# A change to a kernel

A Trainium2 kernel in Tile. Each change is traced through the code before it is run; then its result is given, and at the end why.

## The inputs

From the reference program:

~~~python
D_MODEL = 1024
BATCH = 1
SEQ = 256
DEPTH = 1
RET_HEADS = 8
RET_DK = 64
RET_DV = 128
RET_CHUNK = 128
DIFF_HEADS = 8
DIFF_DK = 64
DIFF_DV = 2 * DIFF_DK
Q_BLOCK = 128
EPS = 1e-6
RET_QK = RET_HEADS * RET_DK
RET_V = RET_HEADS * RET_DV
DIFF_QK = DIFF_HEADS * 2 * DIFF_DK
DIFF_V = DIFF_HEADS * DIFF_DV
IN_SPLITS = (RET_QK, RET_QK, RET_V, RET_V, DIFF_QK, DIFF_QK, DIFF_V, DIFF_V, D_MODEL, D_MODEL)
N_IN = 2 * RET_QK + 2 * RET_V + 2 * DIFF_QK + 2 * DIFF_V + 2 * D_MODEL
DEPTH_2 = 2
N_A = DEPTH_2 // 2
N_B = DEPTH_2 - N_A
N_HEADS = 16
HEAD_DIM = D_MODEL // N_HEADS
D_FF = 2816
CONV_WIDTH = 31
RMS_EPS = 1e-6
LN_EPS = 1e-5
HALF_STEP = 0.5
_drawn_inputs = setup_inputs
def setup_inputs(seed=0):
    out = dict(first_inputs(seed))
    for name, value in second_inputs(seed + 1).items():
        if name != "x":
            out[name + "_2"] = value
    return out
def setup_inputs(seed=0):
    import zlib
    import numpy as np
    out = dict(_drawn_inputs(seed))
    spreads = {}
    factors = {'ret_norm_g': 8.0,
     'diff_q_norm_g': 8.0,
     'diff_k_norm_g': 8.0,
     'diff_lq1': 200.0,
     'diff_lk1': 46.352,
     'diff_lq2': 8.0,
     'diff_lk2': 8.0,
     'diff_sub_norm_g': 8.0,
     'ffn1_norm_2': 5.305,
     'mix_norm_2': 4.666,
     'ffn2_norm_2': 6.256,
     'conv_b_pw1_2': 32.222,
     'conv_b_dw_2': 22.959,
     'conv_ln_g_2': 19.764,
     'conv_ln_b_2': 39.9,
     'conv_b_pw2_2': 28.198,
     'kv_norm_2': 18.5,
     'final_norm_2': 25.778}
    for name, (base, spread) in spreads.items():
        noise = np.random.default_rng([zlib.crc32(name.encode()), seed]).standard_normal(out[name].shape)
        drawn = base * np.exp(spread * noise) if base else spread * noise
        out[name] = __import__('jax').numpy.asarray(drawn.astype(out[name].dtype))
    for name, factor in factors.items():
        out[name] = (out[name] * factor).astype(out[name].dtype)
    return out
~~~

## The kernel

This version passes the check below. Parts that the changes do not touch are left out, as marked.

~~~python
from contextlib import ExitStack
import numpy as np
import concourse.bass as bass
import concourse.tile as tile
from concourse import mybir
F32 = mybir.dt.float32
F32R = mybir.dt.float32r
AF = mybir.ActivationFunctionType
ALU = mybir.AluOpType
AX = mybir.AxisListType
P = 128
S = 256
D = 1024
KD = D // P
DFF = 2816
KF = DFF // P
FSPLIT = (0, 8, 15, 22)
TAPS = 31
PAD = TAPS - 1
EPS = 1e-6
LN_EPS = 1e-5
# ... lines 22 to 27 stand in the diff
    ("b_pw1", 16), ("b_dw", 8), ("ln_g", 8), ("ln_b", 8), ("b_pw2", 8), ("w_dw", 8 * TAPS),
]
PCOL = {}
NPC = 0
# ... lines 32 to 38 stand in the diff
    CCOL[_n] = (NCC, _w)
    NCC += _w
class Weights:
    def __init__(self, nc, raw, hi, lo, order, ahead_dma, ahead_split):
        self.nc, self.raw, self.hi, self.lo = nc, raw, hi, lo
        self.order = order
        self.ad, self.asp = ahead_dma, ahead_split
        self.raws, self.pairs = [], []
        self.pos = 0
    def _dma(self, i):
        ap = self.order[i]
        n = ap.shape[1] * ap.shape[2]
        t = self.raw.tile([P, SLOT], F32, tag="wraw", name=f"wraw{i}")
        self.nc.sync.dma_start(out=t[:, :n], in_=ap.rearrange("p a b -> p (a b)"))
        self.raws.append(t)
    def _split(self, i):
        ap = self.order[i]
        n = ap.shape[1] * ap.shape[2]
        r = self.raws[i]
        h = self.hi.tile([P, SLOT], F32R, tag="whi", name=f"whi{i}")
        l = self.lo.tile([P, SLOT], F32R, tag="wlo", name=f"wlo{i}")
        self.nc.scalar.activation(h[:, :n], r[:, :n], AF.Copy)
        self.nc.vector.tensor_tensor(l[:, :n], r[:, :n], h.bitcast(F32)[:, :n], op=ALU.subtract)
        self.raws[i] = None
        sh = dict(a=ap.shape[1])
        self.pairs.append((
            h[:, :n].rearrange("p (a b) -> p a b", **sh), l[:, :n].rearrange("p (a b) -> p a b", **sh)
        ))
    def fill(self):
        last = len(self.order)
        while len(self.pairs) < min(self.pos + self.asp, last):
            while len(self.raws) < min(len(self.pairs) + self.ad, last):
                self._dma(len(self.raws))
            self._split(len(self.pairs))
        while len(self.raws) < min(len(self.pairs) + self.ad, last):
            self._dma(len(self.raws))
    def fill1(self):
        while len(self.raws) < 3:
            self._dma(len(self.raws))
        self._split(0)
    def next(self):
        self.fill()
        w = self.pairs[self.pos]
        self.pairs[self.pos] = None
        self.pos += 1
        return w
class Rows:
    def __init__(self, gens=()):
        self.q = list(gens)
    def add(self, g):
        self.q.append(g)
    def tick(self):
        for g in list(self.q):
            try:
                next(g)
            except StopIteration:
                self.q.remove(g)
    def drain(self):
        while self.q:
            self.tick()
def block_kernel(tc, A, out, taps=None):
    nc = tc.nc
    taps = taps or {}
    es = ExitStack()
    with es:
        body(es, tc, nc, A, out, taps)
def body(es, tc, nc, A, out, taps):
    PSUM = bass.MemoryType.PSUM
    const = es.enter_context(tc.tile_pool(name="const", bufs=1))
    rawp = es.enter_context(tc.tile_pool(name="rawp", bufs=5))
    hip = es.enter_context(tc.tile_pool(name="hip", bufs=5))
    lop = es.enter_context(tc.tile_pool(name="lop", bufs=5))
    xp = es.enter_context(tc.tile_pool(name="xp", bufs=1))
    small = es.enter_context(tc.tile_pool(name="small", bufs=2))
    plin = es.enter_context(tc.tile_pool(name="plin", bufs=3, space=PSUM))
    psc = es.enter_context(tc.tile_pool(name="psc", bufs=2, space=PSUM))
    pat = es.enter_context(tc.tile_pool(name="pat", bufs=2, space=PSUM))
    psm = es.enter_context(tc.tile_pool(name="psm", bufs=1, space=PSUM))
    es.enter_context(tc.manual_schedule())
    def tap(name, t, shape):
        if name in taps:
            nc.sync.dma_start(out=taps[name], in_=t)
    w_in = A["w_in"]
    order = []
# ... lines 123 to 135 left out
    def ffn_order(nm, l):
        o = []
        for f in range(KF):
            o += [A[nm + "g"][l, f], A[nm + "u"][l, f]]
        for n in range(KD):
            o += [A[nm + "d"][l, n][:, a:b, :] for a, b in zip(FSPLIT, FSPLIT[1:])]
        return o
    order += ffn_order("f1", 0)
    for c in range(KD):
        order += [A["w_p1"][c], A["w_p1"][8 + c]]
    order += [A["w_p2"][c] for c in range(KD)]
# ... lines 147 to 159 stand in the diff
    nc.scalar.dma_start(out=prm, in_=A["params"])
# ... lines 161 to 168 stand in the diff
    def cc(name):
        o, n = CCOL[name]
        return cst[:, o:o + n]
    ident = cc("ident")
    ones = const.tile([P, P], F32, name="ones")
    nc.vector.memset(ones, 1.0)
    epst = const.tile([P, 2], F32, name="epst")
    nc.vector.memset(epst[:, 0:1], EPS)
    nc.vector.memset(epst[:, 1:2], LN_EPS)
# ... lines 178 to 184 left out
    ident_r = const.tile([P, P], F32R, name="ident_r")
    def mm(o, l, r, start, stop, **kw):
        nc.tensor.matmul(o, l, r, start=start, stop=stop, **kw)
    def mm3(o, wh, wl, xh, xl, start, stop, **kw):
        mm(o, wh, xh, start, False, **kw)
        mm(o, wh, xl, False, False, **kw)
        mm(o, wl, xh, False, stop, **kw)
    def split(dst_hi, dst_lo, src):
        nc.scalar.activation(dst_hi, src, AF.Copy)
        nc.vector.tensor_tensor(dst_lo, src, dst_hi.bitcast(F32), op=ALU.subtract)
# ... lines 195 to 204 stand in the diff
            self.x = [newx(t) for t, _, _ in targets]
# ... lines 206 to 219 stand in the diff
            elif k < KD - 1:
                sq = small.tile([P, S], F32, tag="nsq", name="nsq")
                nc.gpsimd.tensor_tensor(sq, h[k], h[k], op=ALU.mult)
                nc.gpsimd.tensor_tensor(self.acc, self.acc, sq, op=ALU.add)
# ... lines 224 to 231 stand in the diff
            nc.scalar.activation(self.R, ss[:, 0:S], AF.Sqrt, scale=1.0 / D, bias=epst[:, 0:1])
            nc.vector.reciprocal(self.R, self.R)
            self.R2 = self.R[:, None, :].to_broadcast([P, 2, S])
        def tokens(self):
            rt = pat.tile([P, 512], F32, tag="at", name="rt")
            for t in range(2):
                mm(rt[:, t:t + 1], self.R[:, t * P:(t + 1) * P], ident[:, 0:1], True, True)
# ... lines 239 to 272 stand in the diff
        return ps.rearrange("p (a b) -> p a b", a=2)
# ... lines 274 to 280 stand in the diff
                    ts = slice(t * P, (t + 1) * P)
                    mm3(ps[t], xh[k][:, ts], xl[k][:, ts], wh[:, j, :], wl[:, j, :],
                        k == 0, k == KD - 1)
            bg.tick()
        for t in range(2):
            nc.scalar.activation(dst[:, t, half_i * 512:(half_i + 1) * 512], ps[t], AF.Copy,
                                 scale=rtok[:, t:t + 1])
    def rsqrt_rows(ss, G, scale, pool):
        r = pool.tile([G, S], F32, tag="rr", name="rr")
        nc.scalar.activation(r, ss, AF.Sqrt, scale=scale, bias=epst[0:G, 0:1])
# ... lines 291 to 293 left out
        split(rh, rl, r)
        return rh, rl
    b1 = ExitStack()
    s8 = b1.enter_context(tc.tile_pool(name="s8", bufs=8))
    at1 = b1.enter_context(tc.tile_pool(name="at1", bufs=1))
    at2 = b1.enter_context(tc.tile_pool(name="at2", bufs=2))
    def big(name, dt=F32):
        return s8.tile([P, KD, S], dt, tag="s8", name=name)
# ... lines 302 to 314 stand in the diff
        for hd in range(8):
            nc.scalar.activation(idh[:, hd, :], ident, AF.Copy, scale=2.0 ** -(hd + 1))
        sel32 = s8.tile([32, 32, 64], F32R, tag="s8", name="sel32")
        nc.scalar.activation(sel32, ident[0:32, 0:32][:, :, None].to_broadcast([32, 32, 64]), AF.Copy)
        lam = at1.tile([P, 4], F32, name="lam")
        prod = at1.tile([P, 2], F32, name="prod")
        nc.vector.tensor_tensor(prod[:, 0:1], pc("lq1"), pc("lk1"), op=ALU.mult)
        nc.vector.tensor_tensor(prod[:, 1:2], pc("lq2"), pc("lk2"), op=ALU.mult)
        lps = pat.tile([P, 512], F32, tag="at", name="lps")
# ... lines 324 to 330 left out
        sg0 = PCOL["sub_g"]
        nc.vector.tensor_scalar(subg, prm[:, sg0:sg0 + 8], 1.0 - LAM_INIT, None, op0=ALU.mult)
        return decay, dist_r, idh, sel32, lam, qg, subg
    qd, kd = big("qd"), big("kd")
    first = True
    for side, dst in enumerate((qd, kd)):
        for c in range(0, 8, 2):
# ... lines 338 to 343 stand in the diff
            else:
                lin2(ps, xh, xl)
            nc.vector.tensor_tensor(dst[:, c:c + 2, :], two(ps), n0.R2, op=ALU.mult)
            for j in range(2):
                sq = at2.tile([P, S], F32, tag="sq", name="sq")
                nc.gpsimd.tensor_tensor(sq, dst[:, c + j, :], dst[:, c + j, :], op=ALU.mult)
                def stat(sq=sq, g=side * 16 + 2 * (c + j)):
                    yield
# ... lines 352 to 354 left out
        if side == 0:
            decay, dist_r, idh, sel32, lam, qg, subg = setup()
# ... lines 357 to 359 left out
    ctx = {}
# ... lines 361 to 366 left out
    def dhead(hd):
        rh, rl = ctx["rows"]
        bc = pat.tile([P, 512], F32, tag="at", name="bc")
        for side in range(2):
# ... lines 371 to 374 left out
        for side, (dst, g) in enumerate(((qd, qg[:, 0:1]), (kd, pc("k_g")))):
# ... lines 376 to 379 left out
        sc = [psc.tile([P, 512], F32, tag="sc", name="sc") for _ in range(2)]
        for j in range(2):
            pr = slice(64 * j, 64 * j + 64)
# ... lines 383 to 388 left out
        for j in range(2):
            for t in range(2):
                cs = slice(0, 256) if t == 0 else slice(256, 384)
# ... lines 392 to 398 left out
        at = at2.tile([P, 384], F32, tag="a", name="a")
        for t in range(2):
            cs = slice(0, 256) if t == 0 else slice(256, 384)
# ... lines 402 to 406 left out
        tp = pat.tile([P, 512], F32, tag="at", name="tp")
# ... lines 408 to 413 left out
        pv = pat.tile([P, 512], F32, tag="at", name="pv")
# ... lines 415 to 421 left out
        for hd in range(8):
# ... lines 423 to 439 left out
    for hf in range(2):
# ... lines 441 to 448 left out
    for hf in range(2):
        linv(xh, xl, hf, vr, n0.rtok, 4)
    bg.drain()
    orr = big("orr")
    def rhead(hd):
        pr = slice(64 * (hd % 2), 64 * (hd % 2) + 64)
        c = hd // 2
        sc = psc.tile([P, 512], F32, tag="sc", name="sc")
# ... lines 457 to 459 left out
        wt = at2.tile([P, 384], F32, tag="a", name="wt")
# ... lines 461 to 463 left out
        pv = pat.tile([P, 512], F32, tag="at", name="pv")
# ... lines 465 to 469 left out
    def head_stats(src, ss):
        for hd in range(8):
            sq = at2.tile([P, S], F32, tag="sq", name="sq")
# ... lines 473 to 477 left out
        for hd in range(8):
            bc = pat.tile([P, 512], F32, tag="at", name="bc")
# ... lines 480 to 495 left out
    ssd2 = psm.tile([P, 512], F32, tag="sm", name="ssd2")
# ... lines 497 to 501 left out
        for hd in range(8):
# ... lines 503 to 505 left out
    bg.drain()
# ... lines 507 to 513 left out
    bg.drain()
    ssr = psm.tile([P, 512], F32, tag="sm", name="ssr")
# ... lines 516 to 522 left out
    bg.drain()
# ... lines 524 to 528 left out
        ps = lint()
        lin2(ps, odhs, odls)
        nc.vector.tensor_tensor(m[:, c:c + 2, :], two(ps), mgd[:, c:c + 2, :], op=ALU.mult)
    bg.drain()
    orhs, orls = [orh[:, k, :] for k in range(8)], [orl[:, k, :] for k in range(8)]
    mh, ml = big("mh", F32R), big("ml", F32R)
    for c in range(0, 8, 2):
        ps = lint()
        lin2(ps, orhs, orls)
        t = at2.tile([P, 2, S], F32, tag="pt", name="gt")
        nc.vector.tensor_tensor(t, two(ps), mgr[:, c:c + 2, :], op=ALU.mult)
        nc.vector.tensor_tensor(t, t, m[:, c:c + 2, :], op=ALU.add)
# ... lines 541 to 661 stand in the diff
    ffn(n3, n4.chunk)
    for k in range(KD):
# ... lines 664 to 674 stand in the diff
    n5 = Norm([("x", "mixn", 8)])
    ffn(n4, n5.chunk)
    for k in range(KD):
        tap(f"l1f1_{k}", h[k], None)
# ... lines 679 to 783 stand in the diff
        o, n = CCOL[name]
        c[:, o:o + n] = a.reshape(P, n)
    p = np.arange(P)[:, None]
    put("ident", np.eye(P, dtype=np.float32))
    k = np.arange(S)[None, :]
    dist = P + p - k
    dist = np.where(dist >= 0, -dist.astype(np.float64), -(2.0 ** 110))
    put("dist", np.concatenate([dist, dist[:, P:]], 1))
# ... lines 792 to 798 stand in the diff
    for hd in range(8):
        rel = n - p
        dec[:, hd] = np.where(rel >= 0, np.exp(np.maximum(rel, 0) * lg[hd]), 0.0) * 0.125
    put("decay", dec)
    return c
def _lay(w):
    k, n = w.shape[-2:]
    lead = w.shape[:-2]
# ... lines 807 to 814 left out
def layout(inp):
    g = {k: np.asarray(v) for k, v in inp.items()}
    A = {}
# ... lines 818 to 835 left out
    prm = np.zeros((P, NPC), np.float32)
    def put(name, a):
        prm[:a.shape[0], PCOL[name]:PCOL[name] + a.shape[1]] = a
# ... lines 839 to 872 left out
~~~

## The check

Each version is built for the chip and then run in the instruction-level simulator with its race detector on. The run must end, and the outputs must be finite and agree with the reference within bounds. A version can fail by a data race, a semaphore race, a deadlock, NaN or inf, wrong values, a read of memory that it has not written, or a refusal by the build. The simulator fills memory that was never written with NaN and refuses most reads of bytes that still belong to an earlier tile. Tile gives a tile its slot at its first write; tiles of one tag take their slots in the order in which the code first writes them, while other ready work may be reordered; a deadlock over slots is found when the kernel is built. The race detector takes semaphore waits and drains, with what follows from them, as order. Queue order serves between TensorE's matmuls and transposes, except in the row-tile case below; on another engine it does not order a compute instruction's write after an earlier compute instruction's read, whatever the distance. It also counts as data races, when nothing orders them, two engines on one PSUM bank and 32-partition quadrant, reads included; two matmuls from different row tiles of one tiling mode into one bank and quadrant; and two Pool instructions in which different Q7 cores both read or both write the same 16 partitions, the cores being counted from each operand's start partition. A wait on an engine's compute instruction covers its earlier compute instructions. Most reads of SBUF or PSUM bytes last written under another tensor's name are refused, padding included.

## Change 1, to the kernel above

~~~diff
--- before.py
+++ after.py
@@ -22,6 +22,11 @@
 NEG = -1.0e30
 LAM_INIT = 0.2
 SLOT = KD * P
+CV_PE = (0, 0, 0, 0, 4, 25, 25, 25)
+CV_POOL = (13, 13, 13, 13, 13, 4, 4, 4)
+CV_EARLY = 60
+CV_RATE = 3
+AD, ASP = 5, 4
 _PCOLS = [
     ("norm_g", 8), ("ret_g", 8), ("sub_g", 8), ("q_g", 1), ("k_g", 1), ("lq1", 1), ("lk1", 1),
     ("lq2", 1), ("lk2", 1), ("f1n", 16), ("mixn", 16), ("f2n", 16), ("kvn", 8), ("finn", 8),
@@ -32,7 +37,7 @@
 for _n, _w in _PCOLS:
     PCOL[_n] = NPC
     NPC += _w
-_CCOLS = [("ident", 128), ("dist", 384), ("tri", 128), ("smask", 384), ("decay", 8 * 256)]
+_CCOLS = [("ident", 128), ("dist", 384), ("tri", 128), ("smask", 256), ("decay", 8 * 256)]
 CCOL = {}
 NCC = 0
 for _n, _w in _CCOLS:
@@ -147,13 +152,11 @@
     order += ffn_order("f2", 0)
     order += [A["w_k"][c] for c in range(KD)]
     order += ffn_order("f1", 1)
-    order += [A["w_q"][c] for c in range(4)]
-    order += [A["w_v"][c] for c in range(4)]
-    order += [A["w_q"][c] for c in range(4, 8)]
-    order += [A["w_v"][c] for c in range(4, 8)]
+    order += [A["w_q"][c] for c in range(KD)]
+    order += [A["w_v"][c] for c in range(KD)]
     order += [A["w_ao"][c] for c in range(KD)]
     order += ffn_order("f2", 1)
-    W = Weights(nc, rawp, hip, lop, order, 5, 4)
+    W = Weights(nc, rawp, hip, lop, order, AD, ASP)
     h_all = xp.tile([P, KD, S], F32, name="h_all")
     h = [h_all[:, k, :] for k in range(KD)]
     prm = const.tile([P, NPC], F32, name="prm")
@@ -161,8 +164,8 @@
     nc.sync.dma_start(out=h_all[:, 0:2, :], in_=A["x"][:, 0:2, :])
     W._dma(0)
     nc.sync.dma_start(out=h_all[:, 2:8, :], in_=A["x"][:, 2:8, :])
-    cst = const.tile([P, 1024], F32, name="cst")
-    nc.gpsimd.dma_start(out=cst, in_=A["consts"][:, 0:1024])
+    cst = const.tile([P, 896], F32, name="cst")
+    nc.gpsimd.dma_start(out=cst, in_=A["consts"][:, 0:896])
     def pc(name, j=0):
         c = PCOL[name] + j
         return prm[:, c:c + 1]
@@ -195,10 +198,17 @@
     xpool = {"x": xp}
     def newx(tag):
         xp = xpool[tag]
-        return (
-            [xp.tile([P, S], F32R, tag=f"{tag}h{k}", name=f"{tag}h{k}") for k in range(KD)],
-            [xp.tile([P, S], F32R, tag=f"{tag}l{k}", name=f"{tag}l{k}") for k in range(KD)],
-        )
+        th = xp.tile([P, KD, S], F32R, tag=f"{tag}h", name=f"{tag}h")
+        tl = xp.tile([P, KD, S], F32R, tag=f"{tag}l", name=f"{tag}l")
+        return [th[:, k, :] for k in range(KD)], [tl[:, k, :] for k in range(KD)], th, tl
+    ev = Rows()
+    def post(g):
+        next(g)
+        ev.add(g)
+    def wnext():
+        w = W.next()
+        ev.tick()
+        return w
     class Norm:
         def __init__(self, targets, stats=True):
             self.targets = targets
@@ -206,14 +216,17 @@
             self.stats = stats
             self.acc = None
         def chunk(self, k):
-            for (tag, gn, gj), (xh, xl) in zip(self.targets, self.x):
-                g = pc(gn, gj + k)
-                nc.scalar.activation(xh[k], h[k], AF.Copy, scale=g)
+            post(self._chunk(k))
+        def _chunk(self, k):
+            for (tag, gn, gj), (xh, xl, _, _) in zip(self.targets, self.x):
+                nc.scalar.activation(xh[k], h[k], AF.Copy, scale=pc(gn, gj + k))
+            self._sums(k)
+            yield
+            for (tag, gn, gj), (xh, xl, _, _) in zip(self.targets, self.x):
                 nc.vector.scalar_tensor_tensor(
-                    out=xl[k], in0=h[k], scalar=g, in1=xh[k].bitcast(F32),
+                    out=xl[k], in0=h[k], scalar=pc(gn, gj + k), in1=xh[k].bitcast(F32),
                     op0=ALU.mult, op1=ALU.subtract)
-            if not self.stats:
-                return
+        def _sums(self, k):
             if k == 0:
                 self.acc = small.tile([P, S], F32, tag="nacc", name="nacc")
                 nc.gpsimd.tensor_tensor(self.acc, h[k], h[k], op=ALU.mult)
@@ -224,8 +237,9 @@
             else:
                 self.sq = small.tile([P, S], F32, tag="nsq7", name="nsq7")
                 nc.scalar.activation(self.sq, h[k], AF.Square)
+        def sums(self):
+            nc.vector.tensor_tensor(self.acc, self.acc, self.sq, op=ALU.add)
         def finish(self):
-            nc.vector.tensor_tensor(self.acc, self.acc, self.sq, op=ALU.add)
             ss = psm.tile([P, 512], F32, tag="sm", name="ss")
             mm(ss[:, 0:S], ones, self.acc, True, True)
             self.R = small.tile([P, S], F32, tag="R", name="R")
@@ -239,34 +253,38 @@
             self.rtok = const.tile([P, 2], F32, tag="rtok", name="rtok")
             nc.vector.tensor_copy(self.rtok, rt[:, 0:2])
     bg = Rows()
-    def lin1(ps, xh, xl, kn=KD):
-        wh, wl = W.next()
-        for k in range(kn):
-            mm3(ps, wh[:, k, :], wl[:, k, :], xh[k], xl[k], k == 0, k == kn - 1)
-        bg.tick()
-    def lin2(ps, xh, xl, late=False, mid=None):
+    def lin2(ps, xh, xl, late=False, hook=None):
         if late:
-            ws = [W.next(), W.next()]
-            for c in range(2):
-                wh, wl = ws[c]
-                for k in range(KD - 1):
+            ws = [wnext(), wnext()]
+            for k in range(KD):
+                for c in range(2):
+                    wh, wl = ws[c]
                     mm3(ps[:, c * S:(c + 1) * S], wh[:, k, :], wl[:, k, :], xh[k], xl[k],
-                        c == 0 and k == 0, False)
-            if mid is not None:
-                mid()
-            k = KD - 1
-            for c in range(2):
-                wh, wl = ws[c]
-                mm3(ps[:, c * S:(c + 1) * S], wh[:, k, :], wl[:, k, :], xh[k], xl[k], False, c == 1)
+                        c == 0 and k == 0, c == 1 and k == KD - 1)
             bg.tick()
             bg.tick()
         else:
             for c in range(2):
-                wh, wl = W.next()
+                wh, wl = wnext()
                 for k in range(KD):
                     mm3(ps[:, c * S:(c + 1) * S], wh[:, k, :], wl[:, k, :], xh[k], xl[k],
                         c == 0 and k == 0, c == 1 and k == KD - 1)
+                if c == 0 and hook is not None:
+                    hook()
                 bg.tick()
+    def pairs(xh, xl, n, evac, norm=None):
+        held = []
+        for i in range(n):
+            ps = lint()
+            def hook():
+                norm.finish()
+                post(evac(0, held.pop()))
+            lin2(ps, xh, xl, late=(i == 0), hook=hook if held else None)
+            if i == 0 and norm is not None:
+                held.append(ps)
+                norm.sums()
+            else:
+                post(evac(i, ps))
     def lint():
         return plin.tile([P, 512], F32, tag="lin", name="lin")
     def two(ps):
@@ -274,7 +292,7 @@
     def linv(xh, xl, half_i, dst, rtok, tiles):
         ps = [lint(), lint()]
         for kq in range(tiles):
-            wh, wl = W.next()
+            wh, wl = wnext()
             for j in range(2):
                 k = kq * 2 + j
                 for t in range(2):
@@ -302,13 +320,14 @@
     n0 = Norm([("x", "norm_g", 0)])
     for k in range(KD):
         n0.chunk(k)
+        ev.drain()
         if k == 1:
             W.fill1()
-    xh, xl = n0.x[0]
+    xh, xl, _, _ = n0.x[0]
     def setup():
         nc.scalar.activation(ident_r, ident, AF.Copy)
         decay = at1.tile([P, 8, 256], F32, name="decay")
-        nc.gpsimd.dma_start(out=decay, in_=A["consts"][:, 1024:].rearrange("p (a b) -> p a b", a=8))
+        nc.gpsimd.dma_start(out=decay, in_=A["consts"][:, 896:].rearrange("p (a b) -> p a b", a=8))
         dist_r = at1.tile([P, 384], F32R, name="dist_r")
         nc.scalar.activation(dist_r, cc("dist"), AF.Copy)
         idh = at1.tile([P, 8, P], F32R, name="idh")
@@ -338,6 +357,7 @@
             ps = lint()
             if first:
                 lin2(ps, xh, xl)
+                n0.sums()
                 n0.finish()
                 ssd = psm.tile([P, 512], F32, tag="sm", name="ssd")
                 first = False
@@ -541,121 +561,211 @@
         split(mh[:, c:c + 2, :], ml[:, c:c + 2, :], t)
     mhs, mls = [mh[:, k, :] for k in range(8)], [ml[:, k, :] for k in range(8)]
     n1 = Norm([("x", "f1n", 0)])
-    for c in range(0, 8, 2):
-        ps = lint()
-        lin2(ps, mhs, mls, late=(c == 0))
+    def mevac(i, ps):
+        hh = h_all[:, 2 * i:2 * i + 2, :]
+        nc.vector.tensor_tensor(hh, two(ps), hh, op=ALU.add)
         for j in range(2):
-            nc.vector.tensor_tensor(h[c + j], ps[:, j * S:(j + 1) * S], h[c + j], op=ALU.add)
-            n1.chunk(c + j)
+            n1.chunk(2 * i + j)
+        yield
+    pairs(mhs, mls, 4, mevac)
     for k in range(KD):
         tap(f"b1_{k}", h[k], None)
     b1.close()
     def ffn(norm, nxt):
-        xh, xl = norm.x[0]
+        xh, xl, _, _ = norm.x[0]
         with tc.tile_pool(name="mid", bufs=1) as midp, tc.tile_pool(name="ftmp", bufs=3) as ft:
             mh, ml = [], []
-            for f in range(KF):
-                ps = lint()
-                lin2(ps, xh, xl, late=(f == 0), mid=norm.finish if f == 0 and norm.stats else None)
+            def evac(f, ps):
                 t = ft.tile([P, 2, S], F32, tag="t", name="t")
                 nc.vector.tensor_tensor(t, two(ps), norm.R2, op=ALU.mult)
                 sg = ft.tile([P, S], F32, tag="sg", name="sg")
                 nc.scalar.activation(sg, t[:, 0, :], AF.Silu)
+                yield
                 mf = ft.tile([P, S], F32, tag="mf", name="mf")
                 nc.vector.tensor_tensor(mf, sg, t[:, 1, :], op=ALU.mult)
                 a = midp.tile([P, S], F32R, name=f"mh{f}")
                 b = midp.tile([P, S], F32R, name=f"ml{f}")
-                split(a, b, mf)
                 mh.append(a)
                 ml.append(b)
+                nc.scalar.activation(a, mf, AF.Copy)
+                yield
+                nc.vector.tensor_tensor(b, mf, a.bitcast(F32), op=ALU.subtract)
+            pairs(xh, xl, KF, evac, norm if norm.stats else None)
             for n in range(KD):
                 ps = lint()
                 for f0, f1 in zip(FSPLIT, FSPLIT[1:]):
-                    wh, wl = W.next()
+                    wh, wl = wnext()
                     for f in range(f0, f1):
                         k = f - f0
                         mm3(ps[:, 0:S], wh[:, k, :], wl[:, k, :], mh[f], ml[f], f == 0, f == KF - 1)
                 nc.vector.scalar_tensor_tensor(out=h[n], in0=ps[:, 0:S], scalar=0.5, in1=h[n],
                                                op0=ALU.mult, op1=ALU.add)
                 nxt(n)
+    NPE = CV_PE
+    NPOOL = CV_POOL
+    w0 = PCOL["w_dw"]
+    def tap_w(c, j):
+        o = w0 + c * TAPS + j
+        return prm[:, o:o + 1]
+    units = [(c, j) for c in range(KD) for j in range(NPOOL[c], NPOOL[c] + NPE[c])]
+    diag = {}
+    def build_diag(pool, us):
+        dg = pool.tile([P, len(us), P], F32, name="dg")
+        for i, (c, j) in enumerate(us):
+            nc.scalar.activation(dg[:, i, :], ident, AF.Copy, scale=tap_w(c, j))
+            diag[c, j] = dg[:, i, :]
+            if i % 2:
+                yield
     def conv(norm, nxt):
-        xh, xl = norm.x[0]
+        xh, xl, _, _ = norm.x[0]
         with tc.tile_pool(name="cv", bufs=1) as cv, tc.tile_pool(name="ct", bufs=3) as ct:
             glu = [cv.tile([P, PAD + S], F32, name=f"glu{c}") for c in range(KD)]
-            y = [cv.tile([P, S], F32, name=f"y{c}") for c in range(KD)]
+            y_all = cv.tile([P, KD, S], F32, name="y_all")
+            y = [y_all[:, c, :] for c in range(KD)]
+            yp = [cv.tile([P, S], F32, name=f"yp{c}") for c in range(KD)]
             for c in range(KD):
                 nc.gpsimd.memset(glu[c][:, 0:PAD], 0.0)
-            w0 = PCOL["w_dw"]
-            def tap_w(c, j):
-                o = w0 + c * TAPS + j
-                return prm[:, o:o + 1]
-            mean = psc.tile([P, 512], F32, tag="sc", name="mean")
             om = cv.tile([P, P], F32, name="om")
             nc.vector.memset(om, 1.0 / D)
-            def conv_chunk(c):
-                nc.vector.tensor_scalar(y[c], glu[c][:, 0:S], tap_w(c, 0), pc("b_dw", c),
-                                        op0=ALU.mult, op1=ALU.add)
-                for j in range(1, TAPS):
-                    nc.vector.scalar_tensor_tensor(out=y[c], in0=glu[c][:, j:j + S], scalar=tap_w(c, j), in1=y[c],
+            banks = [psc.tile([P, 512], F32, tag="sc", name="yd") for _ in range(2)]
+            banks += [pat.tile([P, 512], F32, tag="at", name="yd") for _ in range(2)]
+            yd = [banks[c % 4][:, (c // 4) * S:(c // 4) * S + S] for c in range(KD)]
+            def win(c, j):
+                return glu[c][:, j:j + S]
+            def pool_lane():
+                for c in range(0, KD, 2):
+                    while c + 1 >= ctx["glu"]:
+                        yield
+                    for j in range(max(NPOOL[c], NPOOL[c + 1])):
+                        for d in (c, c + 1):
+                            if j >= NPOOL[d]:
+                                continue
+                            if j == 0:
+                                nc.scalar.activation(yp[d], win(d, j), AF.Identity, scale=tap_w(d, j),
+                                                     bias=pc("b_dw", d))
+                            else:
+                                pr = ct.tile([P, S], F32, tag="pr", bufs=4, name="pr")
+                                nc.scalar.activation(pr, win(d, j), AF.Copy, scale=tap_w(d, j))
+                                nc.gpsimd.tensor_tensor(yp[d], yp[d], pr, op=ALU.add)
+                                yield
+                    ctx["pool_done"] = c + 2
+            def dve_unit(c, j, first):
+                if first:
+                    nc.vector.tensor_scalar(yd[c], win(c, j), tap_w(c, j), None, op0=ALU.mult)
+                else:
+                    nc.vector.scalar_tensor_tensor(out=yd[c], in0=win(c, j), scalar=tap_w(c, j), in1=yd[c],
                                                    op0=ALU.mult, op1=ALU.add)
-                    if j % 4 == 3:
+            def merge(d):
+                nc.vector.tensor_tensor(y[d], yd[d], yp[d], op=ALU.add)
+                if NPE[d]:
+                    nc.vector.tensor_tensor(y[d], y[d], ctx["ype"][d], op=ALU.add)
+                ctx["ready"].append(d)
+            def dve_lane():
+                for c in range(0, KD, 2):
+                    while c + 1 >= ctx["glu"]:
                         yield
-                mm(mean[:, 0:S], om, y[c], c == 0, c == KD - 1)
-            def conv_all():
+                    js = [range(NPOOL[d] + NPE[d], TAPS) for d in (c, c + 1)]
+                    for i in range(max(len(js[0]), len(js[1]))):
+                        for d, r in zip((c, c + 1), js):
+                            if i < len(r):
+                                dve_unit(d, r[i], i == 0)
+                                yield
+                    if c == 4:
+                        merge(0)
+                        merge(1)
+                        yield
+            def pe_lane():
                 for c in range(KD):
-                    while c >= ctx["glu"]:
+                    if not NPE[c]:
+                        continue
+                    if c % 2 == 0 or not NPE[c - 1]:
+                        bank = lint()
+                    ps = bank[:, (c % 2) * S:(c % 2) * S + S]
+                    for i in range(NPE[c]):
+                        j = NPOOL[c] + i
+                        mm(ps, diag[c, j], win(c, j), i == 0, i == NPE[c] - 1)
                         yield
-                    yield from conv_chunk(c)
-            ctx["glu"] = 0
-            bg.add(conv_all())
-            for c in range(KD):
-                ps = lint()
-                lin2(ps, xh, xl, late=(c == 0), mid=norm.finish if c == 0 else None)
+                    ctx["ype"][c] = ps
+            ctx.update(glu=0, pool_done=0, ype={}, ready=[])
+            def lane(g, n):
+                while True:
+                    for _ in range(n):
+                        try:
+                            next(g)
+                        except StopIteration:
+                            return
+                    yield
+            bg.add(lane(pool_lane(), 3))
+            bg.add(lane(dve_lane(), CV_RATE))
+            if len(units) > CV_EARLY:
+                bg.add(build_diag(cv, units[:len(units) - CV_EARLY]))
+            def evac(c, ps):
                 t = ct.tile([P, 2, S], F32, tag="t", name="t")
                 nc.vector.tensor_tensor(t, two(ps), norm.R2, op=ALU.mult)
                 sg = ct.tile([P, S], F32, tag="sg", name="sg")
                 nc.scalar.activation(sg, t[:, 1, :], AF.Sigmoid, bias=pc("b_pw1", 8 + c))
+                yield
                 nc.vector.scalar_tensor_tensor(out=glu[c][:, PAD:], in0=t[:, 0, :], scalar=pc("b_pw1", c), in1=sg,
                                                op0=ALU.add, op1=ALU.mult)
                 ctx["glu"] = c + 1
+            pairs(xh, xl, KD, evac, norm)
+            ev.drain()
+            mean = psm.tile([P, 512], F32, tag="sm", name="mean")
+            bg.add(lane(pe_lane(), 6))
             bg.drain()
-            mn = ct.tile([P, S], F32, tag="mn", name="mn")
+            nc.scalar.preload_act_table(AF.Sqrt)
+            for c in range(2, KD):
+                merge(c)
+            for i, c in enumerate(ctx["ready"]):
+                mm(mean[:, 0:S], om, y[c], i == 0, i == KD - 1)
+            mn = ct.tile([P, S], F32, tag="mn", bufs=1, name="mn")
             nc.scalar.activation(mn, mean[:, 0:S], AF.Copy)
-            var = psc.tile([P, 512], F32, tag="sc", name="var")
-            for c in range(KD):
-                nc.vector.tensor_tensor(y[c], y[c], mn, op=ALU.subtract)
-                sq = ct.tile([P, S], F32, tag="sq", name="sq")
-                nc.scalar.activation(sq, y[c], AF.Square)
-                for t in range(2):
-                    mm(var[:, t:t + 1], sq[:, t * P:(t + 1) * P], ones[:, 0:1],
-                       c == 0 and t == 0, c == KD - 1 and t == 1)
-            r = ct.tile([P, 4], F32, tag="lr", name="lr")
-            nc.scalar.activation(r[:, 0:2], var[:, 0:2], AF.Sqrt, scale=1.0 / D, bias=epst[:, 1:2])
-            nc.vector.reciprocal(r[:, 2:4], r[:, 0:2])
-            rb = psm.tile([P, 512], F32, tag="sm", name="rb")
-            for t in range(2):
-                mm(rb[:, t * P:(t + 1) * P], r[:, 2 + t:3 + t].to_broadcast([P, P]), ident, True, True)
-            zh, zl = newx("x")
-            for c in range(KD):
-                nc.vector.tensor_tensor(y[c], y[c], rb[:, 0:S], op=ALU.mult)
-                z = ct.tile([P, S], F32, tag="z", name="z")
-                nc.scalar.activation(z, y[c], AF.Silu, scale=pc("ln_g", c), bias=pc("ln_b", c))
-                split(zh[c], zl[c], z)
+            mn2 = mn[:, None, :].to_broadcast([P, 2, S])
+            var = psm.tile([P, 512], F32, tag="sm", name="var")
             for c in range(0, KD, 2):
-                ps = lint()
-                lin2(ps, zh, zl, late=(c == 0))
+                yy = y_all[:, c:c + 2, :]
+                nc.vector.tensor_tensor(yy, yy, mn2, op=ALU.subtract)
+                sq = ct.tile([P, 2, S], F32, tag="t", name="sq")
+                nc.scalar.activation(sq, yy, AF.Square)
                 for j in range(2):
-                    n = c + j
+                    mm(var[:, 0:S], om, sq[:, j, :], c + j == 0, c + j == KD - 1)
+            r = ct.tile([P, S], F32, tag="lr", bufs=1, name="lr")
+            nc.scalar.activation(r, var[:, 0:S], AF.Sqrt, bias=epst[:, 1:2])
+            nc.scalar.preload_act_table(AF.Silu)
+            nc.vector.reciprocal(r, r)
+            r2 = r[:, None, :].to_broadcast([P, 2, S])
+            zh, zl, zh_all, zl_all = newx("x")
+            zs = []
+            for c in range(0, KD + 2, 2):
+                if c < KD:
+                    yy = y_all[:, c:c + 2, :]
+                    nc.vector.tensor_tensor(yy, yy, r2, op=ALU.mult)
+                    z = ct.tile([P, 2, S], F32, tag="t", name="z")
+                    zs.append(z)
+                    for j in range(2):
+                        nc.scalar.activation(z[:, j, :], y[c + j], AF.Silu, scale=pc("ln_g", c + j),
+                                             bias=pc("ln_b", c + j))
+                if c > 0:
+                    split(zh_all[:, c - 2:c, :], zl_all[:, c - 2:c, :], zs[c // 2 - 1])
+            def evac2(i, ps):
+                for j in range(2):
+                    n = 2 * i + j
                     nc.vector.scalar_tensor_tensor(out=h[n], in0=ps[:, j * S:(j + 1) * S], scalar=pc("b_pw2", n),
                                                    in1=h[n], op0=ALU.add, op1=ALU.add)
                     nxt(n)
+                yield
+            pairs(zh, zl, 4, evac2)
     xpool["y"] = es.enter_context(tc.tile_pool(name="yp", bufs=1))
     n2 = Norm([("x", "mixn", 0)])
+    dgs = ExitStack()
+    bg.add(build_diag(dgs.enter_context(tc.tile_pool(name="dgp", bufs=1)), units[len(units) - CV_EARLY:]))
     ffn(n1, n2.chunk)
+    bg.drain()
     for k in range(KD):
         tap(f"f1_{k}", h[k], None)
     n3 = Norm([("y", "f2n", 0)])
     conv(n2, n3.chunk)
+    dgs.close()
     for k in range(KD):
         tap(f"cv_{k}", h[k], None)
     n4 = Norm([("x", "f1n", 8), ("y", "kvn", 0)])
@@ -664,11 +774,11 @@
         tap(f"f2_{k}", h[k], None)
     kvp = es.enter_context(tc.tile_pool(name="kvp", bufs=1))
     kt = kvp.tile([P, KD, S], F32, name="kt")
-    kvh, kvl = n4.x[1]
-    for c in range(0, KD, 2):
-        ps = lint()
-        lin2(ps, kvh, kvl, late=(c == 0), mid=n4.finish if c == 0 else None)
-        nc.vector.tensor_tensor(kt[:, c:c + 2, :], two(ps), n4.R2, op=ALU.mult)
+    kvh, kvl, _, _ = n4.x[1]
+    def kevac(i, ps):
+        nc.vector.tensor_tensor(kt[:, 2 * i:2 * i + 2, :], two(ps), n4.R2, op=ALU.mult)
+        yield
+    pairs(kvh, kvl, 4, kevac, n4)
     n4.tokens()
     kv_rtok = n4.rtok
     n4.stats = False
@@ -679,105 +789,123 @@
     with tc.tile_pool(name="sa", bufs=1) as sa, tc.tile_pool(name="sb", bufs=2) as sb:
         qt = sa.tile([P, KD, S], F32, name="qt")
         vt = sa.tile([P, 2, D], F32, name="vt")
-        ntri = sa.tile([P, P], F32, name="ntri")
-        nc.vector.tensor_scalar(ntri, cc("tri"), -1.0, None, op0=ALU.mult)
-        nones = sa.tile([P, P], F32, name="nones")
-        nc.vector.memset(nones, -1.0)
-        smask = sa.tile([P, 384], F32R, name="smask")
-        nc.scalar.activation(smask, cc("smask"), AF.Copy)
+        ntri = sa.tile([P, P], F32R, name="ntri")
+        nc.scalar.activation(ntri, cc("tri"), AF.Copy, scale=-1.0)
+        nones = sa.tile([P, P], F32R, name="nones")
+        nc.scalar.activation(nones, ones, AF.Copy, scale=-1.0)
+        smask = sa.tile([P, 2, S], F32R, name="smask")
+        nc.scalar.activation(smask, cc("smask")[:, None, 0:S].to_broadcast([P, 2, S]), AF.Copy)
         xpool["o"] = sa
-        oh, ol = newx("o")
+        oh, ol, _, _ = newx("o")
         wts = {}
-        def shead(hd):
-            pr = slice(64 * (hd % 2), 64 * (hd % 2) + 64)
-            c = hd // 2
-            z = psc.tile([P, 512], F32, tag="sc", name="z")
-            mm(z[:, 0:384], ident_r, smask, True, False)
-            mm(z[:, 0:256], kt[pr, c, 0:P], qt[pr, c, :], False, False)
-            mm(z[:, 256:384], kt[pr, c, P:S], qt[pr, c, P:S], False, True)
-            yield
-            e = sb.tile([P, 384], F32, tag="e", name="e")
-            nc.scalar.activation(e, z[:, 0:384], AF.Abs)
+        def spair(c):
+            zx = psc.tile([P, 512], F32, tag="sc", name="zx")
+            zy = pat.tile([P, 512], F32, tag="at", name="zy")
+            mm(zx, ident_r, smask.rearrange("p a b -> p (a b)"), True, False)
+            mm(zy[:, 0:S], ident_r, smask[:, :, 0:P], True, False)
+            for j in range(2):
+                pr = slice(64 * j, 64 * j + 64)
+                mm(zx[:, j * S:(j + 1) * S], kt[pr, c, 0:P], qt[pr, c, :], False, j == 1)
+                mm(zy[:, j * P:(j + 1) * P], kt[pr, c, P:S], qt[pr, c, P:S], False, j == 1)
+            e = sb.tile([P, 768], F32, tag="e", name="e")
+            nc.scalar.activation(e[:, 0:512], zx, AF.Abs)
+            nc.scalar.activation(e[:, 512:768], zy[:, 0:S], AF.Abs)
             nc.scalar.activation(e, e, AF.Exp, scale=-1.0)
             nc.scalar.activation(e, e, AF.Ln, bias=1.0)
-            sp = sb.tile([P, 384], F32, tag="sp", name="sp")
-            nc.vector.scalar_tensor_tensor(out=sp, in0=z[:, 0:384], scalar=0.0, in1=e, op0=ALU.max, op1=ALU.add)
+            yield
+            sp = sb.tile([P, 768], F32, tag="sp", name="sp")
+            nc.vector.scalar_tensor_tensor(out=sp[:, 0:512], in0=zx, scalar=0.0, in1=e[:, 0:512],
+                                           op0=ALU.max, op1=ALU.add)
+            nc.vector.scalar_tensor_tensor(out=sp[:, 512:768], in0=zy[:, 0:S], scalar=0.0, in1=e[:, 512:768],
+                                           op0=ALU.max, op1=ALU.add)
+            sh = sb.tile([P, 768], F32R, tag="sh", name="sh")
+            sl = sb.tile([P, 768], F32R, tag="sl", name="sl")
+            split(sh, sl, sp)
             yield
             kw = dict(skip_group_check=True)
-            mm(z[:, 0:256], ntri, sp[:, 0:256], False, False, **kw)
-            mm(z[:, 128:256], nones, sp[:, 256:384], False, False, **kw)
-            mm(z[:, 256:384], ntri, sp[:, 256:384], False, True, **kw)
-            yield
-            wt = sa.tile([P, 384], F32, tag="wt", bufs=10, name="wt")
-            nc.scalar.activation(wt, z[:, 0:384], AF.Exp)
-            wts[hd] = wt
-        pvs = {}
+            far = zx.rearrange("p (a b) -> p a b", a=2)[:, :, P:S]
+            for m in (sh, sl):
+                m1 = m[:, 512:768].rearrange("p (a b) -> p a b", a=2)
+                mm(zx, ntri, m[:, 0:512], False, False, **kw)
+                mm(far, nones, m1, False, m is sl, **kw)
+                mm(zy[:, 0:S], ntri, m[:, 512:768], False, m is sl, **kw)
+            wt = sa.tile([P, 768], F32, tag="wt", bufs=8, name="wt")
+            nc.scalar.activation(wt[:, 0:512], zx, AF.Exp)
+            nc.scalar.activation(wt[:, 512:768], zy[:, 0:S], AF.Exp)
+            wts[c] = wt
         def spv(c):
-            pv = pat.tile([P, 512], F32, tag="at", name="pv")
+            pv = psm.tile([P, 512], F32, tag="sm", name="pv")
+            wt = wts.pop(c)
             for j in range(2):
                 hd = 2 * c + j
                 ds_ = slice(hd * 64, hd * 64 + 64)
                 pr = slice(64 * j, 64 * j + 64)
-                wt = wts.pop(hd)
-                mm(pv[pr, 0:256], vt[:, 0, ds_], wt[:, 0:256], True, False)
-                mm(pv[pr, 128:256], vt[:, 1, ds_], wt[:, 256:384], False, True)
+                mm(pv[pr, 0:256], vt[:, 0, ds_], wt[:, j * S:(j + 1) * S], True, False)
+                mm(pv[pr, 128:256], vt[:, 1, ds_], wt[:, 512 + j * P:512 + (j + 1) * P], False, True)
             of = sb.tile([P, S], F32, tag="of", name="of")
             nc.vector.tensor_copy(of, pv[:, 0:256])
             split(oh[c], ol[c], of)
-        def heads(cs):
-            for c in cs:
-                while c >= ctx["q"]:
-                    yield
-                a, b = shead(2 * c), shead(2 * c + 1)
-                for _ in range(4):
-                    for g in (a, b):
-                        try:
-                            next(g)
-                        except StopIteration:
-                            pass
-                    yield
-        def pvgen(cs, hf):
-            for c in cs:
-                while ctx["v"] <= hf or 2 * c + 1 not in wts:
+        def heads():
+            run = []
+            c = 0
+            while c < KD or run:
+                for g in list(run):
+                    try:
+                        next(g)
+                    except StopIteration:
+                        run.remove(g)
+                if c < KD and len(run) < 2 and c < ctx["q"]:
+                    g = spair(c)
+                    next(g)
+                    run.append(g)
+                    c += 1
+                yield
+        def pvgen():
+            for c in range(KD):
+                while ctx["v"] <= c // 4 or c not in wts:
                     yield
                 yield
                 spv(c)
-                yield
         ctx["q"], ctx["v"] = 0, 0
-        bg.add(heads(range(8)))
-        bg.add(pvgen(range(4), 0))
-        xh5, xl5 = n5.x[0]
+        bg.add(heads())
+        bg.add(pvgen())
+        xh5, xl5, _, _ = n5.x[0]
+        def qevac(i, ps):
+            c = 2 * i
+            nc.vector.scalar_tensor_tensor(out=qt[:, c:c + 2, :], in0=two(ps), scalar=0.125, in1=n5.R2,
+                                           op0=ALU.mult, op1=ALU.mult)
+            if c == 0:
+                nc.scalar.preload_act_table_set("natural_log_exp_and_others")
+            ctx["q"] = c + 2
+            yield
+        pairs(xh5, xl5, 4, qevac, n5)
         for hf in range(2):
-            for c in range(4 * hf, 4 * hf + 4, 2):
-                ps = lint()
-                lin2(ps, xh5, xl5, late=(c == 0), mid=n5.finish if c == 0 else None)
-                nc.vector.scalar_tensor_tensor(out=qt[:, c:c + 2, :], in0=two(ps), scalar=0.125, in1=n5.R2,
-                                               op0=ALU.mult, op1=ALU.mult)
-                ctx["q"] = c + 2
             linv(kvh, kvl, hf, vt, kv_rtok, 4)
             ctx["v"] = hf + 1
-            if hf == 1:
-                bg.add(pvgen(range(4, 8), 1))
         bg.drain()
         n6 = Norm([("x", "f2n", 8)])
-        for c in range(0, KD, 2):
-            ps = lint()
-            lin2(ps, oh, ol, late=(c == 0))
+        def oevac(i, ps):
+            hh = h_all[:, 2 * i:2 * i + 2, :]
+            nc.vector.tensor_tensor(hh, two(ps), hh, op=ALU.add)
             for j in range(2):
-                n = c + j
-                nc.vector.tensor_tensor(h[n], ps[:, j * S:(j + 1) * S], h[n], op=ALU.add)
-                n6.chunk(n)
+                n6.chunk(2 * i + j)
+            yield
+        pairs(oh, ol, 4, oevac)
     for k in range(KD):
         tap(f"sa_{k}", h[k], None)
     n7 = Norm([])
-    ffn(n6, n7.chunk)
-    n7.finish()
-    with tc.tile_pool(name="fin", bufs=2) as fin:
-        for k in range(KD):
-            o = fin.tile([P, S], F32, tag="o", bufs=4, name="o")
-            nc.vector.scalar_tensor_tensor(out=o, in0=h[k], scalar=pc("finn", k), in1=n7.R,
-                                           op0=ALU.mult, op1=ALU.mult)
-            (nc.sync if k % 2 else nc.scalar).dma_start(out=out[:, k, :], in_=o)
+    with tc.tile_pool(name="fin", bufs=1) as fin:
+        hg = fin.tile([P, KD, S], F32, name="hg")
+        def last(n):
+            nc.scalar.activation(hg[:, n, :], h[n], AF.Copy, scale=pc("finn", n))
+            n7.chunk(n)
+        ffn(n6, last)
+        nc.scalar.preload_act_table(AF.Sqrt)
+        n7.sums()
+        n7.finish()
+        for k in range(0, KD, 2):
+            nc.vector.tensor_tensor(hg[:, k:k + 2, :], hg[:, k:k + 2, :], n7.R2, op=ALU.mult)
+            (nc.sync if k % 4 else nc.scalar).dma_start(out=out[:, k:k + 2, :], in_=hg[:, k:k + 2, :])
 def _const_table():
     c = np.zeros((P, NCC), np.float32)
     def put(name, a):
@@ -792,7 +920,7 @@
     q = np.arange(P)[None, :]
     put("tri", (p >= q).astype(np.float32))
     sm = np.where(p < q, 0.0, NEG)
-    put("smask", np.concatenate([sm, np.zeros((P, P)), sm], 1))
+    put("smask", np.concatenate([sm, np.zeros((P, P))], 1))
     lg = np.log1p(-np.exp2(-5.0 - np.arange(8, dtype=np.float64)))
     n = np.arange(S)[None, :]
     dec = np.zeros((P, 8, 256))
~~~

### Trace

1. Hunks in the diff's order.
- Constants: `CV_PE`, `CV_POOL`, `CV_EARLY = 60`, `AD, ASP = 5, 4`.
- `smask` shrinks to 256 columns; `cst` to 896; `decay` starts at 896.
- Weight order: all `w_q`, then all `w_v`.
- `newx`: one `[P, KD, S]` tile per tag `xh`, `xl`; new queue `ev`, `post`, `wnext`.
- `Norm`: the `xl` write is deferred; `sums` is split from `finish`.
- `lin2`, `pairs`: first bank held, `finish` moved into a hook (tags `lin`, `sm`).
- Block 1: `ev.drain()`, `n0.sums()`, `mevac`.
- `ffn`: `evac` becomes a generator.
- `conv`: taps split over ScalarE/Pool (`yp`), VectorE (`yd` in `sc`/`at` banks), TensorE (`diag`, `lin`); new mean and variance in `sm`.
- Pool `dgp`; `kevac`.
- Attention: `spair(c)` with banks `zx` (`sc`), `zy` (`at`), tiles `e`, `sp`, `sh`, `sl`, `wt`.
- Final norm through `hg`; shorter `smask` table.

2. Constants. 128 + 384 + 128 + 256 = 896, which matches `cst` and the `decay` offset. The table's `smask` is `[sm, zeros]`, 256 wide. Sizes agree.

3. Is the deferred `xl[7]` traced before its reader? `chunk(7)` posts the generator, and the next `lin2(late=True)` begins with `ws = [wnext(), wnext()]`, each running `ev.tick()`. The write therefore precedes the matmuls. For `mevac`, `oevac` and `evac2` with i = 3, chunks 6 and 7 are queued inside `post` and finish on that same tick. `_sums(7)` runs before the `yield`, so `self.sq` exists when `norm.sums()` follows pair 0. For `n7` there are no targets and nothing is deferred.

4. `pairs` by hand in `ffn`. At i = 0 the bank is held. At i = 1 the hook runs `finish` (setting `R2`) and posts `evac(0)`, then `evac(1)` is posted; two of three `lin` slots are live. At i = 21, `evac(21)` is posted; the first down-projection `wnext` appends `mh[21]` and the second writes `ml[21]`. Index f = 21 is read after the third `wnext` (`FSPLIT` 15..22). `evac(20)` finished during pair 21's two ticks. Appends come in order of f. This closes.

5. Convolution counts. `sum(CV_PE)` = 79, so `units[:19]` go to `cv` and `units[19:]` to `dgp`. The first builder needs about 10 ticks and gets 16 in `pairs`; the second is drained before `conv`. Taps: c = 0 gives 13 + 0 + 18, c = 4 gives 13 + 4 + 14, c = 5 gives 4 + 25 + 2, each 31. The bias enters once, at `j == 0`.

6. Are `merge(0)` and `merge(1)` traced after `yp[0]`, `yp[1]` are complete? The pool lane needs 24 steps for that pair at 3 per tick, 8 ticks. The VectorE lane reaches `c == 4`'s end after 36 + 36 + 16 = 88 steps, about 30 ticks. Yes. The other merges follow `bg.drain()`. `yd[0]` and `yd[4]` share bank 0, touched by VectorE alone.

7. `pe_lane` banks: c = 4 takes `lint()`, c = 5 reuses it, c = 6 takes another, c = 7 reuses it. At c = 5, `i == 0` clears the bank's written-bits, but group 4 is complete and its data stays. The merge reads one PSUM input per instruction. Two `lin` slots are enough. `mean` then `var` share the single `sm` slot, and `mn` is copied out between them.

8. Space. During `conv`: weights 3 × 5 × 4 KiB = 60; `xp` 8 + 16 = 24; `y` pool 16; `dgp` 30; `cv` 9 + 8 + 8 + 0.5 + 9.5 = 35; `ct` 15; `small` 8; `const` about 6. The total is near 194 KiB of about 208. During attention: `sa` about 59, `sb` 26, `kvp` 8, the rest 114, about 207 KiB. In bytes per partition: weights 61440, `xp` 24576, `y` pool 16384, `kvp` 8192, `small` 8192, `sa` 8192 + 8192 + 512 + 512 + 2048 + 16384 + 24576 = 60416, `sb` 4 × 6144 + 2048 = 26624, `const` 3584 + 1440 + 512 + 512 + about 64 = 6112. The sum is 211936 against about 212,800. It fits by about 1 KiB; lines 178 to 184 are left out, so further `const` tiles cannot be counted.

9. `spair(c)`, the score matmuls, c = 0:
- mask: `mm(zx, ident_r, ...)` and `mm(zy[:, 0:S], ...)`, K = 128;
- j = 0: `kt[0:64]`, `qt[0:64]` into `zx[:, 0:256]`, then into `zy[:, 0:128]`;
- j = 1: `kt[64:128]`, `qt[64:128]` into `zx[:, 256:512]`, then into `zy[:, 128:256]`.

The operands at j = 0 start at partition 0 with 64 rows; at j = 1 they start at partition 64. The Trainium skill, "TensorE: Matmul & The Clock Gate", states that the row position of a tile comes from where the operands start in SBUF. These are two row tiles of one 64-row mode. Each output has M = 128 and covers all four quadrants of `zx`, and likewise of `zy`.

10. Does anything order j = 0 against j = 1 in `zx`? The removed `shead` gave each head its own tile, `z = psc.tile(...)`, so the two row tiles wrote different banks. Now one tile holds both. The two writes cover disjoint columns, neither reads what the other produced, and no other engine's instruction lies between them as a dependency. Only the `zy` matmul of j = 0 sits between them in the queue. Two TensorE instructions get queue order, which the check does not accept across row tiles of one tiling mode in one bank and quadrant. The Trainium skill, "PSUM — Partial Sum Buffer", states that different row tiles cannot access one bank at once, and that software must synchronise them. The same pair recurs in `zy`, and for every c from 0 to 7. This is a PSUM bank conflict.

11. Remaining attention places. `spv` writes `pv[pr, ...]` with K = 128 into different quadrants, which are column tiles and allowed. `heads` runs two pairs at most, matching two `sc` and two `at` slots. `wt` has eight slots for eight pairs. Mask layout: `zx` holds `[sm, 0]` per head, `zy` holds `sm` per head, and `far` selects queries 128..255 per head, the same sums as before. ScalarE reads `zx` before VectorE does, ordered through `e`. `sh`, `sl`, `ntri`, `nones` are written as F32R by ScalarE or VectorE before TensorE reads them. `pvgen` holds pair c until `ctx["v"] > c // 4`.

12. The tail scales `h` by `finn` into `hg`, then by `R2`; `n7` still sums the unscaled `h`. The product is unchanged.

13. Weighing. A refusal at build would come first, but the printed lines give no certain one: the attention space total is tight yet under the limit. The row-tile conflict of step 10 is present on every schedule, first in `spair(0)`, and no earlier fault was found. The forecast is a data race on bank `zx`.

Verdict before the run: it fails with a data race (chance of passing: 8 in 100).

### Result

The version failed with a data race.

~~~text
PsumBankConflict: PSUM bank conflict (core 0): PE WRITE(zx_12484) and the earlier PE WRITE(zx_12484) both use PSUM bank 3, partitions 0-31, and nothing orders them: the earlier instruction is PE instruction #8029 and engine PE is only synchronized with PE instructions through #8026. PSUM collision: two Tensor Engine matmuls from different row tiles (stationary operands at SBUF partitions 0 and 64, tiling mode 64x128) write the same PSUM bank quadrant (partitions 0-127 and 0-127) without ordering. The PE array runs different row tiles of one tiling mode concurrently; on trn2 this is NRT error 1004 (PSUM_COLLISION) at 4 or more fp32 columns per matmul and silently wrong sums at 1-2 columns.
Prior Instruction I-12488 :  PE Matmult wait:S[DVE_49]>=984 out=[dt.float32@zx_12484_set:[[512, 128], [1, 256]]] in=[dt.float32@qt_12373_set:[[2048, 64], [1, 256]], dt.float32@kt_9808_set:[[2048, 64], [1, 128]]] start_tensor_calc=False stop_tensor_calc=False tile_size=(64, 128) tile_position=(0, 0) 
Current Instruction I-12490 :  PE Matmult out=[dt.float32@zx_12484_set+256:[[512, 128], [1, 256]]] in=[dt.float32@qt_12373_set+131072:[[2048, 64], [1, 256]], dt.float32@kt_9808_set+131072:[[2048, 64], [1, 128]]] start_tensor_calc=False stop_tensor_calc=True tile_size=(64, 128) tile_position=(64, 0)  update:S[PE_49]+=5
~~~

## Trying a fix

Step 10 found this fault: I-12488 is its j = 0 write of `zx`, I-12490 its j = 1 write, row positions 0 and 64 in bank 3. The repair gives each head its own bank, `zx` or `zy`, which mends the `zy` pair as well.

~~~diff
--- before.py
+++ after.py
@@ -802,20 +802,19 @@
             zx = psc.tile([P, 512], F32, tag="sc", name="zx")
             zy = pat.tile([P, 512], F32, tag="at", name="zy")
-            mm(zx, ident_r, smask.rearrange("p a b -> p (a b)"), True, False)
-            mm(zy[:, 0:S], ident_r, smask[:, :, 0:P], True, False)
-            for j in range(2):
+            for j, z in enumerate((zx, zy)):
                 pr = slice(64 * j, 64 * j + 64)
-                mm(zx[:, j * S:(j + 1) * S], kt[pr, c, 0:P], qt[pr, c, :], False, j == 1)
-                mm(zy[:, j * P:(j + 1) * P], kt[pr, c, P:S], qt[pr, c, P:S], False, j == 1)
+                mm(z[:, 0:384], ident_r, smask.rearrange("p a b -> p (a b)")[:, 0:384], True, False)
+                mm(z[:, 0:256], kt[pr, c, 0:P], qt[pr, c, :], False, False)
+                mm(z[:, 256:384], kt[pr, c, P:S], qt[pr, c, P:S], False, True)
             e = sb.tile([P, 768], F32, tag="e", name="e")
-            nc.scalar.activation(e[:, 0:512], zx, AF.Abs)
-            nc.scalar.activation(e[:, 512:768], zy[:, 0:S], AF.Abs)
+            nc.scalar.activation(e[:, 0:384], zx[:, 0:384], AF.Abs)
+            nc.scalar.activation(e[:, 384:768], zy[:, 0:384], AF.Abs)
             nc.scalar.activation(e, e, AF.Exp, scale=-1.0)
             nc.scalar.activation(e, e, AF.Ln, bias=1.0)
             yield
             sp = sb.tile([P, 768], F32, tag="sp", name="sp")
-            nc.vector.scalar_tensor_tensor(out=sp[:, 0:512], in0=zx, scalar=0.0, in1=e[:, 0:512],
+            nc.vector.scalar_tensor_tensor(out=sp[:, 0:384], in0=zx[:, 0:384], scalar=0.0, in1=e[:, 0:384],
                                            op0=ALU.max, op1=ALU.add)
-            nc.vector.scalar_tensor_tensor(out=sp[:, 512:768], in0=zy[:, 0:S], scalar=0.0, in1=e[:, 512:768],
+            nc.vector.scalar_tensor_tensor(out=sp[:, 384:768], in0=zy[:, 0:384], scalar=0.0, in1=e[:, 384:768],
                                            op0=ALU.max, op1=ALU.add)
             sh = sb.tile([P, 768], F32R, tag="sh", name="sh")
@@ -824,13 +823,12 @@
             yield
             kw = dict(skip_group_check=True)
-            far = zx.rearrange("p (a b) -> p a b", a=2)[:, :, P:S]
             for m in (sh, sl):
-                m1 = m[:, 512:768].rearrange("p (a b) -> p a b", a=2)
-                mm(zx, ntri, m[:, 0:512], False, False, **kw)
-                mm(far, nones, m1, False, m is sl, **kw)
-                mm(zy[:, 0:S], ntri, m[:, 512:768], False, m is sl, **kw)
+                for j, z in enumerate((zx, zy)):
+                    o = 384 * j
+                    mm(z[:, 128:256], nones, m[:, o + 256:o + 384], False, False, **kw)
+                    mm(z[:, 0:384], ntri, m[:, o:o + 384], False, m is sl, **kw)
             wt = sa.tile([P, 768], F32, tag="wt", bufs=8, name="wt")
-            nc.scalar.activation(wt[:, 0:512], zx, AF.Exp)
-            nc.scalar.activation(wt[:, 512:768], zy[:, 0:S], AF.Exp)
+            nc.scalar.activation(wt[:, 0:384], zx[:, 0:384], AF.Exp)
+            nc.scalar.activation(wt[:, 384:768], zy[:, 0:384], AF.Exp)
             wts[c] = wt
         def spv(c):
@@ -841,6 +839,7 @@
                 ds_ = slice(hd * 64, hd * 64 + 64)
                 pr = slice(64 * j, 64 * j + 64)
-                mm(pv[pr, 0:256], vt[:, 0, ds_], wt[:, j * S:(j + 1) * S], True, False)
-                mm(pv[pr, 128:256], vt[:, 1, ds_], wt[:, 512 + j * P:512 + (j + 1) * P], False, True)
+                o = 384 * j
+                mm(pv[pr, 0:256], vt[:, 0, ds_], wt[:, o:o + 256], True, False)
+                mm(pv[pr, 128:256], vt[:, 1, ds_], wt[:, o + 256:o + 384], False, True)
             of = sb.tile([P, S], F32, tag="of", name="of")
             nc.vector.tensor_copy(of, pv[:, 0:256])
~~~

In the 64-row mode, row position 0 now writes only `zx` and 64 only `zy`, so no bank takes two row tiles of one mode. Each head fills 256 + 128 = 384 columns, and two heads fill the 768 of `e`, `sp` and `wt`, so space stays equal. The flat `smask` begins with `sm`, zeros, `sm`, the old mask. The risk is a column slip or a second fault in the unrun tail; neither shows in the code, so a pass is likely. Chance of passing: 87 in 100.

The patched version passed the check.

The run confirms that one bank per head cures the fault: `zx` and `zy` each take the 64-row matmuls of one head. The mask, `ntri` and `nones` matmuls still write both banks from row position 0, but with all 128 rows, so they are not a second row tile of the 64-row mode. The patch adds no line that orders matmuls, and pairing by chunk stays. It gives up the shared 512-column layout: the `nones` and `ntri` matmuls of a pair go from six to eight. The last 128 columns of flat `smask` are still written but no longer read. The patched version was not run on a chip.

## Why change 1 failed

The rule that decides the case is in the Trainium skill, "PSUM — Partial Sum Buffer": different row tiles cannot access one bank at once, so software must order them, and disjoint columns do not help.

A chip can be harmed: the same page reports error 1004 for such writes at four or more fp32 columns, and these write 256 and 128.

The trace in hindsight. Step 10 decided it, on the row positions from step 9. One number in step 8 is false: it gives the parameter tile `prm` 1440 bytes, but the widths in `_PCOLS` add up to 390 columns, 1560 bytes. The sum is then 212056, still under about 212,800, so the conclusion does not change. Step 8 could not count the left-out lines; the build accepting the kernel settles that space sufficed.

The failing run stopped at `zx` of pair 0, after that bank's mask matmul but before the j = 1 write of `zy`, the later sums of step 11 and the tail of step 12. The patched version ran through `heads`, `pvgen` and the tail of step 12, which it leaves as they were. It replaces the mask layout and the `far` sums of step 11 by a layout per head, so its pass does not test those two.

To carry over. When a change packs several matmuls of fewer than 128 rows into one PSUM bank, check the start partition of each matmul's operands: within one tiling mode, outputs in one bank and quadrant must come from the same row tile or be explicitly ordered, even on disjoint columns.
